# A change to a kernel

A Trainium2 kernel in raw Bass. Each change is traced through the code before it is run; then its result is given, and at the end why.

## The inputs

From the reference program:

~~~python
D_MODEL = 1024
BATCH = 1
SEQ = 512
DEPTH = 1
GRID_W = 64
CTX_LEN = 256
SSD_HEADS = 8
SSD_HEAD_DIM = 64
SSD_INNER = SSD_HEADS * SSD_HEAD_DIM
SSD_STATE = 64
SSD_GROUPS = 2
SSD_CONV = 5
SSD_XBC = SSD_INNER + 2 * SSD_GROUPS * SSD_STATE
SSD_COLS = SSD_INNER + SSD_XBC + 2 * SSD_HEADS
HG_HEADS = 4
HG_DK = 128
HG_DV = 128
HG_INNER = HG_HEADS * HG_DV
HG_COLS = 5 * HG_INNER
D_MIX = SSD_INNER + HG_INNER
IN_COLS = SSD_COLS + HG_COLS
CHUNK = 64
N_EXPERTS = 32
TOP_K = 4
D_FF = D_MODEL
SWIGLU_ALPHA = 1.702
SWIGLU_LIMIT = 7.0
MOE_BLOCK = 128
EPS = 1e-6
kernel_name = 'hybrid_ssd_hgrn2_moe_diffusion_block'
_drawn_inputs = setup_inputs
def setup_inputs(seed: int = 0) -> dict:
    key = jax.random.key(seed)
    ks = jax.random.split(key, 26)
    f32 = jnp.float32
    nrm = lambda k, shape, s: jax.random.normal(k, shape, f32) * s
    dt0 = jnp.exp(jax.random.uniform(ks[10], (DEPTH, 2, SSD_HEADS), f32, math.log(1e-3), math.log(1e-1)))
    return {
        'x': nrm(ks[0], (BATCH, SEQ, D_MODEL), 1.0),
        'c': nrm(ks[1], (BATCH, D_MODEL), 1.0),
        'ctx': nrm(ks[2], (BATCH, CTX_LEN, D_MODEL), 1.0),
        'c_ctx': nrm(ks[3], (D_MODEL,), 1.0),
        'ada_w': nrm(ks[4], (DEPTH, D_MODEL, 6 * D_MODEL), 0.5 * D_MODEL ** -0.5),
        'ada_b': nrm(ks[5], (DEPTH, 6 * D_MODEL), 0.02),
        'mix_pre_norm': 1.0 + nrm(ks[6], (DEPTH, D_MODEL), 0.02),
        'mix_post_norm': 1.0 + nrm(ks[7], (DEPTH, D_MODEL), 0.02),
        'w_in': nrm(ks[8], (DEPTH, D_MODEL, IN_COLS), D_MODEL ** -0.5),
        'w_out': nrm(ks[9], (DEPTH, D_MIX, D_MODEL), D_MIX ** -0.5),
        'ssd_conv_w': nrm(ks[11], (DEPTH, SSD_CONV, SSD_XBC), SSD_CONV ** -0.5),
        'ssd_conv_b': nrm(ks[12], (DEPTH, SSD_XBC), 0.02),
        'ssd_dt_bias': dt0 + jnp.log(-jnp.expm1(-dt0)),
        'ssd_a_log': jnp.log(jax.random.uniform(ks[13], (DEPTH, 2, SSD_HEADS), f32, 1.0, 16.0)),
        'ssd_d': 1.0 + nrm(ks[14], (DEPTH, SSD_HEADS), 0.1),
        'ssd_norm': 1.0 + nrm(ks[15], (DEPTH, SSD_INNER), 0.02),
        'hg_lb': 1.0 + nrm(ks[16], (DEPTH + 1, 2, HG_INNER), 0.1),
        'hg_norm': 1.0 + nrm(ks[17], (DEPTH, HG_INNER), 0.02),
        'ffn_pre_norm': 1.0 + nrm(ks[18], (DEPTH, D_MODEL), 0.02),
        'ffn_post_norm': 1.0 + nrm(ks[19], (DEPTH, D_MODEL), 0.02),
        'router_w': nrm(ks[20], (DEPTH, D_MODEL, N_EXPERTS), D_MODEL ** -0.5),
        'router_b': nrm(ks[21], (DEPTH, N_EXPERTS), 0.01),
        'moe_w1': nrm(ks[22], (DEPTH, N_EXPERTS, D_MODEL, 2 * D_FF), D_MODEL ** -0.5),
        'moe_b1': nrm(ks[23], (DEPTH, N_EXPERTS, 2 * D_FF), 0.02),
        'moe_w2': nrm(ks[24], (DEPTH, N_EXPERTS, D_FF, D_MODEL), D_FF ** -0.5),
        'moe_b2': nrm(ks[25], (DEPTH, N_EXPERTS, D_MODEL), 0.02),
    }
def setup_inputs(seed=0):
    import zlib
    import numpy as np
    out = dict(_drawn_inputs(seed))
    spreads = {}
    factors = {'ctx': 5.511,
     'c_ctx': 6.275,
     'mix_pre_norm': 2.938,
     'mix_post_norm': 3.113,
     'ssd_conv_b': 3.393,
     'ssd_norm': 4.904,
     'hg_lb': 8.0,
     'hg_norm': 5.884,
     'ffn_post_norm': 25.707,
     'router_b': 4.283,
     'moe_b1': 8.0,
     'moe_b2': 8.0,
     'ssd_d': 2.751}
    for name, (base, spread) in spreads.items():
        noise = np.random.default_rng([zlib.crc32(name.encode()), seed]).standard_normal(out[name].shape)
        drawn = base * np.exp(spread * noise) if base else spread * noise
        out[name] = __import__('jax').numpy.asarray(drawn.astype(out[name].dtype))
    for name, factor in factors.items():
        out[name] = (out[name] * factor).astype(out[name].dtype)
    return out
~~~

## The kernel

This version passes the check below. Parts that the changes do not touch are left out, as marked.

~~~python
from contextlib import ExitStack
import numpy as np
import concourse.bass as bass
from concourse import mybir
F32 = mybir.dt.float32
BF16 = mybir.dt.bfloat16
U32 = mybir.dt.uint32
ALU = mybir.AluOpType
ACT = mybir.ActivationFunctionType
AX = mybir.AxisListType.X
P = 128
D = 1024
KD = D // P
SEQ, CTX = 512, 256
GRID_W = 64
ROWS = SEQ // GRID_W
NL, NCX = SEQ // P, CTX // P
NT = NL + NCX
# ... lines 19 to 22 left out
HH, HD = 4, 128
HIN = HH * HD
NE, TOPK, DFF = 32, 4, 1024
# ... lines 26 to 35 left out
CW = CONV - 4
# ... lines 37 to 40 left out
LOADS = [("ada", j) for j in range(4)] + [(n, 0) for n in ("ff", "fb", "q", "v", "xs", "bcd")] + \
# ... lines 42 to 48 left out
TAIL = [("ada", j) for j in range(4, 12)]
OUTS = [(n, t) for t in range(NL) for n in ("out0", "out1")]
UNITS = FIRST + MAIN + BACK1 + TAIL + BACK_G + BACK_Z + OUTS
NU = {u: i for i, u in enumerate(UNITS)}
# ... lines 53 to 56 left out
CC, _o = {}, 0
for _n, _w in (("c", 16), ("mpre", 8), ("fpre", 8), ("cw", 30), ("cb", 6), ("adb", 48)):
    CC[_n] = slice(_o, _o + _w)
    _o += _w
NCC = _o
# ... lines 62 to 67 left out
NSM = RR["gbias"] - RR["snorm"]
# ... lines 69 to 78 left out
    m.append(np.eye(P, dtype=bool))
# ... lines 80 to 111 left out
def program(nc, x, ctx_in, cols, rows, w_ada, w_in, w_out, w_rt, w1, w2, bb, cf_in, cu_in, rc_in, out):
    with ExitStack() as es:
        sems = {}
        def sem(n):
            if n not in sems:
                sems[n] = es.enter_context(nc.semaphore(n))
            return sems[n]
        def sb(n, shape, dt=F32):
            return es.enter_context(nc.sbuf_tensor(n, shape, dt))
        cf = sb("cf", [P, NCF])
        cu = sb("cu", [P, 7, P], U32)
        ident, le, ge, gt, lt, ones, iota = [cf[:, i * P:(i + 1) * P] for i in range(7)]
        colv = sb("colv", [P, NCC])
# ... lines 125 to 134 stand in the diff
        dts = sb("dts", [P, 5, NT, 16])
        ea = sb("ea", [P, 2, NL, HH])
        tot = sb("tot", [P, 3, NL, 16])
        eal = sb("eal", [P, 16])
        ARENA = 48152
        arena = sb("arena", [P, ARENA])
# ... lines 141 to 146 left out
        def at(o, n, pat=None, **kw):
            v = arena[:, o:o + n]
            return v.rearrange(pat, **kw) if pat else v
        HT, W0, LA0, K0, CXR0 = take(KD * 768), take(8192), take(4096), take(4096), take(6 * CW)
        QV0, S0, T0, LB0, HN0 = take(5120), take(4096), take(5632), take(2048), take(4096)
# ... lines 152 to 154 left out
        W = at(W0, 8192, "p (b k n) -> p b k n", b=2, k=KD)
        la = at(LA0, 4096, "p (d c n) -> p d c n", d=2, c=NL)
        kk = at(K0, 4096, "p (d c n) -> p d c n", d=2, c=NL)
        lac = at(CXR0, 2048, "p (d c n) -> p d c n", d=2, c=NCX)
        kc = at(CXR0 + 2048, 2048, "p (d c n) -> p d c n", d=2, c=NCX)
        cv = at(CXR0, 6 * CW, "p (m n) -> p m n", m=6)
        qT = at(QV0, 2048, "p (h t) -> p h t", h=HH)
        vv = at(QV0 + 2048, 3072, "p (c n) -> p c n", c=NT)
        HS = at(S0, 4096, "p (d c n) -> p d c n", d=2, c=NL)
        Gs = at(T0, 1024, "p (d h t) -> p d h t", d=2, h=HH)
        eG = at(T0 + 1024, 1024, "p (d h t) -> p d h t", d=2, h=HH)
        kT = at(T0 + 2048, 1024, "p (d h t) -> p d h t", d=2, h=HH)
        EE = at(T0 + 3072, 2048, "p (b w h t) -> p b w h t", b=2, w=2, h=HH)
        scr = at(T0 + 5120, 512, "p (h t) -> p h t", h=HH)
# ... lines 169 to 178 stand in the diff
        gg = at(K0, 2048, "p (c n) -> p c n", c=NL)
        SS = at(K0 + 2048, 2048, "p (d c n) -> p d c n", d=2, c=NL)
        xs = at(S0, 3072, "p (t n) -> p t n", t=NT)
        Bt = at(S0 + 3072, 768, "p (t n) -> p t n", t=NT)
        vw = at(T0, 1024, "p (b n) -> p b n", b=2)
        CB = at(T0 + 1024, 512, "p (d g t) -> p d g t", d=2, g=SG)
        ES = at(T0 + 1536, 2048, "p (d h t) -> p d h t", d=2, h=SH)
        ys = at(T0 + 3584, 1024, "p (b n) -> p b n", b=2)
        yt = at(T0 + 5120, 512)
        junk2 = at(T0 + 4608, 1024)
        mixT = at(QV0, 4096, "p (k t) -> p k t", k=KD)
        mt = at(S0, 4096, "p (c n) -> p c n", c=NL)
        x1 = at(LA0, 4096, "p (c n) -> p c n", c=NL)
# ... lines 192 to 199 stand in the diff
        M0 = 40960
        xg = at(M0, 1024)
        xgT = at(M0 + 1024, 1024, "p (k t) -> p k t", k=KD)
        xgTL = at(M0 + 1024, 512, "p (k t) -> p k t", k=KD)
        glu, lin, sg = [at(M0 + 2048 + 512 * j, 512) for j in range(3)]
        aT = at(M0 + 3584, 1024, "p (k t) -> p k t", k=KD)
        aTL = at(M0 + 3584, 512, "p (k t) -> p k t", k=KD)
        yv = at(M0 + 4608, 1024)
        bpt = at(M0 + 5632, 1536).bitcast(BF16)
        BIASH, BIASL = slice(0, 3), slice(32, 35)
# ... lines 210 to 251 left out
        ps = [pall[:, b, :] for b in range(8)]
# ... lines 253 to 256 left out
        ada_d = nc.dram_tensor("ada_d", (8, 512), F32, kind="Internal").ap()
# ... lines 258 to 262 left out
        def heads(ap, w=64):
            return ap.unsqueeze(2).to_broadcast([ap.shape[0], ap.shape[1], w])
        def chained(eng):
            n = {}
            def done(ins, s):
                ins.then_inc(sem(s), 1)
                n[s] = n.get(s, 0) + 1
                eng.wait_ge(sem(s), n[s])
            return done
        HSTEPS = [(d, s if d == 0 else NL - 1 - s) for s in range(NL - 1) for d in range(2)]
        STEPS = [(0, 0), (0, 1), (1, 0), (1, 1)] + [s for t in range(NL - 1) for s in ((0, NCX + t), (1, NT - 1 - t))]
        MIXES = [(k, c) for c in range(NL) for k in "oy"]
        slots1 = {}
        _b = BACK1 + TAIL + BACK_G
        for c in range(NL):
            for L in range(7):
                if _b:
                    slots1[c, L] = _b.pop(0)
        block = es.enter_context(nc.Block())
        @block.sync
# ... lines 283 to 330 stand in the diff
            nc.sync.dma_start(mf[:], ada_d.rearrange("a b -> (a b)")[D:3 * D].rearrange("(m p) -> p m", p=P),
                              allow_slow_non_contiguous=True).then_inc(sem("post_in"), 16)
            for h in range(2):
                nc.sync.dma_start(gw[:, h, :], ada_d.rearrange("a (q b) -> q (a b)", q=1)[:, 3 * D * h:3 * D * h + D].to_broadcast([P, D]))\
                  .then_inc(sem("post_in"), 16)
            nc.sync.dma_start(rt, w_rt.rearrange("(k p) e -> p k e", p=P)).then_inc(sem("post_in"), 16)
            o = RR["gbias"]
            nc.sync.dma_start(pst, rows[:, o:o + 4096].rearrange("a (b n) -> a b n", b=4).to_broadcast([P, 4, D]))\
              .then_inc(sem("post_in"), 16)
            nc.sync.dma_start(x1, x.rearrange("(c p) n -> p c n", p=P)).then_inc(sem("res_in"), 16)
            def load_slot(s, e):
                if s < 16:
                    h, k = s % 8 // 4, s % 4
                    src = w1[e, k * 256:(k + 1) * 256, h * 1024:(h + 1) * 1024]
                else:
                    src = w2[e, (s - 16) * 256:(s - 15) * 256, :]
                nc.sync.dma_start(wr[s], src.rearrange("a (k p) n -> p (a k) n", p=P)).then_inc(sem(f"slot_in{s}"), 16)
# ... lines 348 to 352 left out
            sp.wait_ge(sem("unit_done"), NU["z", NL - 1] + 1)
# ... lines 354 to 356 left out
            sp.wait_ge(sem("bias_stored"), 48)
            load_bias_heavy(FIRST_E)
            sp.wait_ge(sem("gw_ready"), 1)
            nc.sync.dma_start(g_d, gw[0:1, 1, :]).then_inc(sem("g_out"), 16)
            for c in range(NL):
                sp.wait_ge(sem("x1_ready"), c + 1)
                nc.sync.dma_start(x1_d[c * P:(c + 1) * P, :], x1[:, c, :]).then_inc(sem("rows_out"), 16)
                sp.wait_ge(sem("xn_ready"), c + 1)
                nc.sync.dma_start(xn_d[c * P:(c + 1) * P, :], x1n[:, c, :]).then_inc(sem("rows_out"), 16)
                if c == 1:
                    sp.wait_ge(sem("unit_done"), len(UNITS))
                    for s in (3, 4, 5, 6, 7, 16, 17, 18, 19):
                        load_slot(s, FIRST_E)
            sp.wait_ge(sem("routed"), 1)
            sp.wait_ge(sem("rows_out"), 32 * NL)
# ... lines 372 to 375 left out
            def load_w1(kind, e, i):
                for s in range(8 * kind, 8 * kind + 8):
                    if i is not None:
                        sp.wait_ge(sem(("heavy_up", "light_up")[kind]), 8 * i + s % 8 + 1)
                    load_slot(s, e)
            def load_w2(e, n):
                for s in range(16, 20):
                    sp.wait_ge(sem("down"), n + s - 15)
# ... lines 384 to 387 left out
            with sp.Fori(0, last) as i:
                el0, eh, el = [expert(2 * i + j) for j in (1, 2, 3)]
                load_w1(0, eh, i)
                sp.wait_ge(sem("bias_free"), 2 * i + 1)
# ... lines 392 to 394 left out
                sp.wait_ge(sem("bias_free"), 2 * i + 2)
# ... lines 396 to 398 left out
            sp.wait_ge(sem("heavy_up"), 8 * blocks)
            nc.sync.dma_start(fx, x1_d.rearrange("(c p) n -> p c n", p=P)).then_inc(sem("res_in"), 16)
            nc.sync.dma_start(gw2, g_d.to_broadcast([P, D])).then_inc(sem("res_in"), 16)
            sp.wait_ge(sem("all_scattered"), 1)
# ... lines 403 to 405 left out
            for c in range(NL):
                if c >= 1:
                    sp.wait_ge(sem("out_ready"), c)
                    nc.sync.dma_start(out[(c - 1) * P:c * P, :], fo[:, (c - 1) % 2]).then_inc(sem(f"out_done{(c - 1) % 2}"), 16)
            sp.wait_ge(sem("out_ready"), NL)
            nc.sync.dma_start(out[(NL - 1) * P:NL * P, :], fo[:, (NL - 1) % 2]).then_inc(sem(f"out_done{(NL - 1) % 2}"), 16)
            sp.wait_ge(sem("out_done0"), 32)
            sp.wait_ge(sem("out_done1"), 32)
        @block.tensor
        def _(pe):
            mm = nc.tensor.matmul
            tp = nc.tensor.transpose
# ... lines 418 to 426 stand in the diff
                if name == "dt":
                    for t in range(NT):
                        for k in range(KD):
                            lhs = hT[:, k, t * P:(t + 1) * P] if t < NCX else hN[:, k, (t - NCX) * P:(t - NCX + 1) * P]
                            last = mm(b[:, t * 16:(t + 1) * 16], lhs, w[:, k, 256:272],
                                      start=k == 0, stop=k == KD - 1)
# ... lines 433 to 441 stand in the diff
                    elif name == "z":
                        o, lhs, rhs = b, hN[:, k, j * P:(j + 1) * P], w[:, k, :]
                    elif name == "q":
                        o, lhs, rhs = b, w[:, k, j * P:(j + 1) * P], hT[:, k, CTX:CTX + SEQ]
                    elif name in ("xl", "bl", "cl"):
                        a = dict(x=j * P, b=0, c=P)[name[0]]
                        o, lhs, rhs = b, w[:, k, a:a + P], hN[:, k, :]
                    elif name in ("xc", "bc"):
                        a = dict(x=j * P, b=0)[name[0]]
                        o, lhs, rhs = b[:, 0:CTX], w[:, k, a:a + P], hT[:, k, 0:CTX]
                    else:
# ... lines 453 to 464 stand in the diff
                pe.wait_ge(sem("x_normed"), t + 1)
                for h in range(2):
                    n = 2 * t + h
                    if n >= 2:
                        pe.wait_ge(sem("h_read"), n - 1)
# ... lines 470 to 493 stand in the diff
            n = 0
            for d in range(2):
                for t in range(NCX):
# ... lines 497 to 505 left out
                for h in range(HH):
                    sl = slice(h * HD, (h + 1) * HD)
# ... lines 508 to 590 left out
            pe.wait_ge(sem("xs_read"), NT)
# ... lines 592 to 623 left out
            def turn_out(n):
# ... lines 625 to 628 left out
                src = osb[:, c] if k == "o" else ys[:, c % 2]
# ... lines 630 to 632 left out
            pe.wait_ge(sem("unit_read"), NU[BACK_Z[-1]] + 1)
            for c in range(NL):
# ... lines 635 to 650 left out
                for g in range(SG):
                    gs = slice(64 * g, 64 * g + 64)
# ... lines 653 to 656 left out
                    turn_out(n)
            turn_out(2 * NL - 1)
            pe.wait_ge(sem("mix_read"), 2 * NL)
# ... lines 660 to 666 stand in the diff
                pe.wait_ge(sem("xn_ready"), c + 1)
                for h in range(2):
                    n = 2 * c + h
                    if n >= 2:
                        pe.wait_ge(sem("hx_read"), n - 1)
                    for m in range(4):
                        last = tp(ps[5 + n % 2][:, m * P:(m + 1) * P], x1n[:, c, (4 * h + m) * P:(4 * h + m + 1) * P], ident)
                    last.then_inc(sem("hx_turned"), 1)
                pe.wait_ge(sem("hx_read"), 2 * (c + 1))
                for k in range(KD):
                    last = mm(ps[3][:, c * NE:(c + 1) * NE], hxT[:, c % 2, k, :], rt[:, k, :], start=k == 0, stop=k == KD - 1)
# ... lines 678 to 707 left out
            pe.sem_inc(sem("act_turned"), 1)
# ... lines 709 to 828 left out
                    down_light(s)
        @block.scalar
        def _(act):
# ... lines 832 to 851 stand in the diff
                elif name == "q":
                    i = A(qT[:, j, :], b, ACT.Silu)
                elif name == "v":
                    i = A(vv[:, j, :], b, ACT.Copy)
                elif name in ("xl", "bl", "cl", "xc", "bc"):
                    m = dict(x=j, b=4, c=5)[name[0]]
                    if m >= 2:
                        act.wait_ge(sem("conv_done"), m - 1)
                    else:
                        act.wait_ge(sem("raw_zeroed"), 1)
                    i = A(raw[:, m % 2, 2:2 + SEQ], b, ACT.Copy) if name[1] == "l" else \
                        A(raw[:, m % 2, 6 + SEQ:6 + SEQ + CTX], b[:, 0:CTX], ACT.Copy)
                elif name == "dt":
                    i = A(dts[:, 0].rearrange("p t n -> p (t n)"), b[:, 0:NT * 16], ACT.Copy)
                elif name == "g":
                    i = A(gg[:, j, :], b, ACT.Silu)
                elif name == "z":
                    i = A(zz[:, j, :], b, ACT.Silu)
                else:
# ... lines 871 to 880 stand in the diff
                    act.wait_ge(sem("h_read"), n + 1)
                    to = hT[:, 4 * h:4 * h + 4, CTX:CTX + SEQ].rearrange("p k (g r) -> p k r g", r=ROWS)
                    src = ps[5 + n % 2].rearrange("p (k r g) -> p k r g", k=4, r=2)
                    for r in range(2):
                        last = A(to[:, :, 2 * c + r, :], src[:, :, r, :], ACT.Copy)
                    last.then_inc(sem("hp_read"), 1)
            square_x(0)
            square_x(1)
            for t in range(NCX, NT):
# ... lines 890 to 915 stand in the diff
                    act.wait_ge(sem("hkw"), n - 1)
                act.wait_ge(sem("hd_done"), n + 1)
                A(tk[:, n % 2, :], ps[3], ACT.Exp).then_inc(sem("hd_exp"), 1)
                n += 1
            for m, (d, c) in enumerate(HSTEPS):
                act.wait_ge(sem("hkw"), min(n - 1, 2 * NCX))
# ... lines 922 to 929 left out
            def sums(c):
                if c:
                    act.wait_ge(sem("e_sub"), 7 * c)
                for d in range(2):
                    act.wait_ge(sem("g_done"), 2 * c + d + 1)
                    A(Gs[:, d].rearrange("p h t -> p (h t)"), ps[3 + d], ACT.Copy).then_inc(sem("g_copied"), 1)
# ... lines 936 to 941 left out
            for c in range(NL):
                for d in range(2):
                    A(eG[:, d].rearrange("p h t -> p (h t)"), ps[3 + d], ACT.Exp).then_inc(sem("g_read"), 1)
                for L in range(8):
# ... lines 946 to 949 left out
                    if c == 2 and L < 6:
                        act.wait_ge(sem("conv_done"), L + 1)
                        A(cv[:, L], cv[:, L], ACT.Silu).then_inc(sem("cv_ready"), 1)
# ... lines 953 to 961 left out
                A(osb[:, c, :], ps[7], ACT.Copy).then_inc(sem("ho_read"), 1)
            act.wait_ge(sem("sdec_done"), 1)
            for d in range(2):
                A(t3[:, :, 8 * d:8 * d + 8], ps[7][:, 48 * d:48 * d + 48].rearrange("p (t n) -> p t n", n=8), ACT.Exp)
                src = ps[7][:, 256 + 32 * d:288 + 32 * d].rearrange("p (c n) -> p c n", n=8)
# ... lines 967 to 971 left out
            for c in range(NL + 1):
# ... lines 973 to 978 left out
                if c:
# ... lines 980 to 982 left out
                    A(ss[:, 2, 3 + c:4 + c], ss[:, 1, 3 + c:4 + c], ACT.Sqrt).then_inc(sem("y_rt"), 1)
                if c < NL:
                    if c:
                        act.wait_ge(sem("mix_ready"), 2 * c - 1)
                    for h in range(HH):
                        sl = slice(h * HD, (h + 1) * HD)
                        done(A(junk2[:, sl], osb[:, c, sl], ACT.Square, accum_out=ss[:, 0, h:h + 1]), "o_sq")
                    act.wait_ge(sem("o_ms"), c + 1)
                    A(ss[:, 2, 0:HH], ss[:, 1, 0:HH], ACT.Sqrt).then_inc(sem("o_rt"), 1)
            outs = list(OUTS)
            read(outs.pop(0))
            read(outs.pop(0))
            for c in range(NL):
                for j, (s, src) in enumerate((("m", mt), ("n", x1))):
                    if s == "m":
                        act.wait_ge(sem("unit_read"), NU["out1", c] + 1)
# ... lines 999 to 1005 stand in the diff
                        read(outs.pop(0))
            act.wait_ge(sem("route_step"), 2)
            A(xrank, ps[1][0:NE, :], ACT.Copy).then_inc(sem("route_kept"), 1)
            act.wait_ge(sem("route_step"), 4)
            A(kmt, ps[4][0:NE, :], ACT.Copy).then_inc(sem("route_kept"), 1)
# ... lines 1011 to 1014 left out
            act.sem_inc(sem("y_ready"), 1)
# ... lines 1016 to 1025 left out
            def gate_heavy(n):
                act.wait_ge(sem("glu_ready"), n)
                A(sg, glu, ACT.Sigmoid, scale=ALPHA).then_inc(sem("sg_ready"), 1)
            def gate_light(n):
                act.wait_ge(sem("glu_ready"), n)
                A(sg[:, 0:256], glu[:, 0:256], ACT.Sigmoid, scale=ALPHA).then_inc(sem("sg_ready"), 1)
            def keep_heavy(hf, n):
                act.wait_ge(sem("act_turned"), n + 1)
                A(aT[:, 4 * hf:4 * hf + 4, :].rearrange("p k t -> p (k t)"), ps[6 + hf], ACT.Copy).then_inc(sem("aT_ready"), 1)
            def keep_light(hf, n):
                act.wait_ge(sem("act_turned"), n + 1)
                A(aTL[:, 4 * hf:4 * hf + 4, :].rearrange("p (g j) t -> p g j t", g=2),
                  ps[6 + hf][:, 0:256].rearrange("p (j g t) -> p g j t", j=2, g=2), ACT.Copy).then_inc(sem("aT_ready"), 1)
# ... lines 1039 to 1041 left out
            with act.Fori(0, blocks) as i:
# ... lines 1043 to 1049 left out
                A(yv, pall[:, 4:6, :].rearrange("p b n -> p (b n)"), ACT.Copy).then_inc(sem("y_ready"), 1)
# ... lines 1051 to 1057 left out
                spread_heavy(1)
                act.wait_ge(sem("down"), 8 * i + 8)
                act.wait_ge(sem("heavy_moved"), i + 2)
                A(yv[:, 0:512], ps[4], ACT.Copy).then_inc(sem("y_ready"), 1)
# ... lines 1062 to 1068 stand in the diff
            tt, ts, stt, cp = nc.vector.tensor_tensor, nc.vector.tensor_scalar, nc.vector.scalar_tensor_tensor, nc.vector.tensor_copy
            done = chained(v)
            def mean(s, col, width, count):
                v.wait_ge(sem(f"{s}_sq"), count * (col.stop - col.start if s == "o" else 1))
# ... lines 1073 to 1087 stand in the diff
                    ks = slice(4 * h, 4 * h + 4)
                    to = hT[:, ks, t * P:(t + 1) * P] if t < NCX else hN[:, ks, (t - NCX) * P:(t - NCX + 1) * P]
                    done(cp(to, ps[5 + (2 * t + h) % 2].rearrange("p (k t) -> p k t", k=4)), "h_read")
            for t in range(NT + 1):
                if t < NT:
# ... lines 1093 to 1131 stand in the diff
                    v.wait_ge(sem("hd_exp"), n + 1)
                    done(tt(kc[:, d, t], kc[:, d, t], tk[:, n % 2], ALU.mult), "hkw")
                    n += 1
                v.wait_ge(sem("hctx_done"), d + 1)
                done(cp(HS[:, d, d * (NL - 1)], ps[4 + d]), "hctx_read")
            for m, (d, c) in enumerate(HSTEPS):
# ... lines 1138 to 1142 left out
                for h in range(HH):
                    sl = slice(h * HD, (h + 1) * HD)
                    last = stt(HS[:, d, c + 1 - 2 * d, sl], HS[:, d, c, sl], ea[:, d, c, h:h + 1], ps[4][:, sl], ALU.mult, ALU.add)
# ... lines 1146 to 1156 left out
            for c in range(NL):
# ... lines 1158 to 1161 left out
                def subtract(L, lv):
# ... lines 1163 to 1174 left out
                    tt(kr, mb, gbr, ALU.subtract).then_inc(sem("e_sub"), 1)
# ... lines 1176 to 1184 left out
                def keep(L, lv):
                    v.wait_ge(sem("level_done"), lv + 1)
                    src = ps[5 + lv % 2].rearrange("p (h t) -> p h t", h=HH)
# ... lines 1188 to 1199 left out
                for L in range(8):
# ... lines 1201 to 1215 left out
                    if (c, L - 1) in slots1 and slots1[c, L - 1] in ready:
                        v.wait_ge(sem("unit_read"), NU[slots1[c, L - 1]] + 1)
# ... lines 1218 to 1220 left out
                if c == 1:
                    v.wait_ge(sem("unit_read"), NU["dt", 0] + 1)
# ... lines 1223 to 1247 left out
            for n, (d, t) in enumerate(STEPS):
# ... lines 1249 to 1255 left out
                else:
                    c = t - NCX
                    to = SS[:, d, c + 1 - 2 * d, :]
# ... lines 1259 to 1264 left out
            def finish_y(c):
# ... lines 1266 to 1268 left out
                v.wait_ge(sem("unit_read"), NU["z", c] + 1)
# ... lines 1270 to 1272 left out
            def finish_o(c):
# ... lines 1274 to 1278 left out
                v.wait_ge(sem("unit_read"), NU["g", c] + 1)
# ... lines 1280 to 1290 left out
            for c in range(NL + 1):
# ... lines 1292 to 1318 left out
                if c < NL:
# ... lines 1320 to 1324 left out
                    for g in range(SG):
                        for d in range(2):
                            o = slice(256 * g, 256 * g + 256)
                            a = 8 * d + 4 * g
                            last = tt(split((y, yt)[d][:, o]), split(ps[7 if g == 0 else 3][:, 256 * d:256 * d + 256]),
                                      heads(tot[:, 2, c, a:a + 4]), ALU.mult)
                    done(last, "v_chain")
                    done(tt(y, y, yt, ALU.add), "v_chain")
                    done(tt(y, y, ps[6], ALU.add), "sy_read")
# ... lines 1334 to 1340 stand in the diff
            done(stt(Af[:], mf[:, 8:16], 1.0, colv[:, CC["fpre"]], ALU.add, ALU.mult), "v_chain")
            v.wait_ge(sem("rc_in"), 16)
            for to, src in ((identb, ident), (leb, le), (onesb, ones), (offH, rcv["offh"]), (offL, rcv["offl"])):
                cp(to, src)
            for to, src in ((rselH, rcv["heavy"]), (rselL, rcv["light"])):
                last = cp(to.rearrange("p c w -> p (c w)"), src)
# ... lines 1347 to 1356 stand in the diff
                    for m in range(4):
                        k = 4 * h + m
                        last = ts(hxT[:, c % 2, k, :], ps[5 + (2 * c + h) % 2][:, m * P:(m + 1) * P], Af[:, k:k + 1],
                                  mf[:, k:k + 1], ALU.mult, ALU.add)
# ... lines 1361 to 1365 left out
                done(cp(topf[:, c], topi[:, c]), "v_chain")
                for k in range(TOPK):
                    last = ts(OH[:, c, k], iota[:, 0:NE], topf[:, c, k:k + 1], None, ALU.is_equal)
# ... lines 1369 to 1378 left out
            done(nc.vector.tensor_reduce(order, cmp, AX, ALU.add), "v_chain")
# ... lines 1380 to 1422 left out
            def swiglu(b, w, n):
# ... lines 1424 to 1426 left out
                ts(g3, u[:, :, :, 0], LIMIT, None, ALU.min).then_inc(sem("glu_ready"), 1)
                ts(l3, u[:, :, :, 1], LIMIT, -LIMIT, ALU.min, ALU.max).then_inc(sem("u_read"), 1)
                v.wait_ge(sem("glu_ready"), n)
                v.wait_ge(sem("u_read"), n)
                stt(l3, l3, 1.0, g3, ALU.add, ALU.mult).then_inc(sem("lin_ready"), 1)
# ... lines 1432 to 1439 left out
            done(nc.vector.tensor_reduce(gsum[:].rearrange("p c a -> p (c a)"), gate[:], AX, ALU.add), "v_chain")
            done(nc.vector.reciprocal(gsum[:], gsum[:]), "v_chain")
            done(tt(gate[:], gate[:], gsum[:].to_broadcast([P, NL, TOPK]), ALU.mult), "v_chain")
            with v.Fori(0, blocks) as i:
                v.wait_ge(sem("heavy_moved"), i + 1)
                v.wait_ge(sem("idx_ready"), 2 * i + 1)
                cp(spH[:], ixH[:, 1:2]).then_inc(sem("sp_ready"), 1)
# ... lines 1447 to 1455 left out
                cp(spL[:], ixL[:, 1:2]).then_inc(sem("sp_ready"), 1)
# ... lines 1457 to 1463 left out
            for c in range(NL):
                v.wait_ge(sem(f"fin_in{c}"), 16)
                if c >= 2:
                    v.wait_ge(sem(f"out_done{c % 2}"), 16)
                o = fo[:, c % 2]
# ... lines 1469 to 1475 stand in the diff
        @block.gpsimd
        def _(pool):
            pool.wait_ge(sem("routed"), 1)
            blocks = pool.value_load(cnt_u[0:1, 0:1], min_val=PAIRS, max_val=NIT - 1)
            pool.sem_inc(sem("heavy_moved"), 1)
            pool.sem_inc(sem("light_moved"), 1)
# ... lines 1482 to 1491 left out
            with pool.Fori(0, blocks) as i:
                pool.wait_ge(sem("idx_ready"), 2 * i + 3)
                pool.wait_ge(sem("xg_turned"), 3 * i + 3)
                pool.sem_inc(sem("moving"), 1)
# ... lines 1496 to 1498 left out
                pool.sem_inc(sem("moving"), 1)
# ... lines 1500 to 1502 left out
                pool.sem_inc(sem("heavy_moved"), 1)
                pool.wait_ge(sem("idx_ready"), 2 * i + 4)
                pool.wait_ge(sem("xg_turned"), 3 * i + 5)
                pool.sem_inc(sem("moving"), 1)
# ... lines 1507 to 1509 left out
                pool.sem_inc(sem("moving"), 1)
# ... lines 1511 to 1513 left out
                pool.sem_inc(sem("light_moved"), 1)
            pool.sem_inc(sem("all_scattered"), 1)
def kernel(x, c, ctx, c_ctx, ada_w, ada_b, mix_pre_norm, mix_post_norm, w_in, w_out, ssd_conv_w, ssd_conv_b, ssd_dt_bias,
# ... lines 1517 to 1528 left out
    rows = np.concatenate([np.asarray(a).reshape(-1) for a in (
# ... lines 1530 to 1532 left out
    cf, cu = consts()
    arrays = dict(x=np.asarray(x)[0], ctx_in=np.asarray(ctx)[0], cols=cols, rows=np.ascontiguousarray(rows),
                  w_ada=np.asarray(ada_w)[0], w_in=np.asarray(w_in)[0], w_out=np.asarray(w_out)[0],
# ... lines 1536 to 1543 left out
~~~

## The check

Each version is built for the chip and then run in the instruction-level simulator with its race detector on. The run must end, and the outputs must be finite and agree with the reference within bounds. A version can fail by a data race, a semaphore race, a deadlock, NaN or inf, wrong values, a read of memory that it has not written, or a refusal by the build. The simulator fills memory that was never written with NaN and refuses most reads of bytes that still belong to an earlier tile.

## Change 1, to the kernel above

~~~diff
--- before.py
+++ after.py
@@ -125,10 +125,10 @@
         rowv = sb("rowv", [P, NSM])
         row = {n: rowv[:, RR[n] - RR["snorm"]:RR[n] - RR["snorm"] + w] for n, w in
                (("snorm", 512), ("hnorm", 512), ("dtb", 16), ("alog", 16), ("dsk", 8), ("rb", 32))}
-        sc = sb("sc", [P, KD, 2])
+        sc = sb("sc", [P, KD, 32])
         mcol = sb("mcol", [P, 16, 2])
         mf = sb("mf", [P, 16])
-        arow2 = sb("arow2", [1, 512])
+        arow = sb("arow", [P, 512])
         Am = sb("Am", [P, KD, 2])
         Af = sb("Af", [P, KD])
         ss = sb("ss", [P, 3, 8])
@@ -169,10 +169,11 @@
         raw = at(LB0, 2 * CONV, "p (b n) -> p b n", b=2)
         lbr = at(LB0, 1024, "p (d n) -> p d n", d=2)
         oml = at(LB0 + 1024, 1024, "p (d n) -> p d n", d=2)
-        xt = at(S0, 2048, "p (b n) -> p b n", b=2)
-        junk = at(T0 + 3072, 1024)
-        lbraw = at(T0, 2048)
-        arow = at(T0 + 4096, 1024, "p (b n) -> p b n", b=2)[0:2]
+        xt = at(S0, 6144, "p (b n) -> p b n", b=NT)
+        junk = at(T0 + 4096, 1024)
+        lbraw = at(T0 + 2048, 2048)
+        adaw = at(LA0, 16384, "p (l k n) -> p l k n", l=4, k=2)
+        Wk = at(W0, 8192, "p (b k n) -> p b k n", b=2, k=2)
         tk = at(T0, 1024, "p (b n) -> p b n", b=2)
         osb = la[:, 0]
         zz = at(LA0 + 2048, 2048, "p (c n) -> p c n", c=NL)
@@ -192,8 +193,8 @@
         pst = at(K0, 4096, "p (a n) -> p a n", a=4)
         x1n = at(K0, 4096, "p (c n) -> p c n", c=NL)
         hxT = at(T0, 2048, "p (b k t) -> p b k t", b=2, k=KD)
-        bsrc = at(LA0, 3072)
-        bparts = at(K0, 4608).bitcast(BF16).rearrange("p (r n) -> p r n", r=3)
+        bsrc = at(S0, 3072)
+        bparts = at(T0, 4608).bitcast(BF16).rearrange("p (r n) -> p r n", r=3)
         WSLOT = [2048 * s for s in range(7)] + [CXR0] + [14336 + 2048 * s for s in range(4)] + [32768 + 2048 * s for s in range(4)] + \
                 [24576 + 2048 * s for s in range(4)]
         wr = [at(o, 2048, "p (k n) -> p k n", k=2) for o in WSLOT]
@@ -283,48 +284,46 @@
         def _(sp):
             nc.sync.dma_start(cf[:], cf_in).then_inc(sem("consts_in"), 16)
             nc.sync.dma_start(colv[:], cols).then_inc(sem("consts_in"), 16)
-            def load_x(t):
-                if t >= 2:
-                    sp.wait_ge(sem("x_turned"), 2 * (t - 1))
-                src = ctx_in[t * P:(t + 1) * P, :] if t < NCX else x[(t - NCX) * P:(t - NCX + 1) * P, :]
-                nc.sync.dma_start(xt[:, t % 2, :], src).then_inc(sem(f"x_in{t % 2}"), 16)
+            def load_x(b):
+                src = ctx_in if b == 0 else x[(b - 1) * 2 * P:b * 2 * P, :]
+                nc.sync.dma_start(xt[:, 2 * b:2 * b + 2, :], src.rearrange("(b p) n -> p b n", p=P)).then_inc(sem(f"x_in{b}"), 16)
             def load(i):
                 name, j = LOADS[i]
-                if i >= 2:
+                if i >= 6:
                     sp.wait_ge(sem("unit_done"), LAST[LOADS[i - 2]] + 1)
                 if name == "ada":
-                    src = w_ada[:, j * 512:(j + 1) * 512]
+                    b, l = j // 4, j % 4
+                    src = w_ada[256 * l:256 * l + 256, 2048 * b:2048 * b + 2048]
+                    to = adaw[:, l] if b == 0 else Wk[:, i % 2]
                 elif name == "out":
                     src = w_out[:, j * 512:(j + 1) * 512]
+                    to = W[:, i % 2]
                 else:
                     src = w_in[:, COL[name][0]:COL[name][0] + COL[name][1]]
-                nc.sync.dma_start(W[:, i % 2, :, 0:src.shape[1]],
-                                  src.rearrange("(k p) n -> p k n", p=P)).then_inc(sem(f"w_in{i % 2}"), 16)
-                if i >= 2 and LOADS[i - 2] in TAIL:
-                    p = LOADS[i - 2][1] - 4
+                    to = W[:, i % 2, :, 0:src.shape[1]]
+                nc.sync.dma_start(to, src.rearrange("(k p) n -> p k n", p=P)).then_inc(sem(f"ada_in{i}" if i in (2, 3) else f"w_in{i % 2}"), 16)
+                if i >= 2 and LOADS[i - 2] in (("ada", 7), ("ada", 11)):
+                    b = LOADS[i - 2][1] // 4 - 1
                     sp.wait_ge(sem("unit_read"), NU[LOADS[i - 2]] + 1)
-                    nc.sync.dma_start(ada_d[p:p + 1, :], arow2[:]).then_inc(sem("ada_out"), 16)
-            load_x(0)
-            load_x(1)
-            load(0)
-            load_x(2)
-            load_x(3)
-            load(1)
-            load_x(4)
-            load_x(5)
+                    for g in range(4):
+                        nc.sync.dma_start(ada_d[4 * b + g:4 * b + g + 1, :], arow[32 * g:32 * g + 1, :]).then_inc(sem("ada_out"), 16)
+            for b in range(NT // 2):
+                load_x(b)
+            for i in range(4):
+                load(i)
             o = RR["snorm"]
+            load(4)
+            sp.wait_ge(sem("x_turned"), 2 * NT)
+            nc.sync.dma_start(lbraw, rows[:, 0:2048].to_broadcast([P, 2048])).then_inc(sem("rows_in"), 16)
             nc.sync.dma_start(bsrc[0:NE, :], bb).then_inc(sem("bias_src"), 16)
-            nc.sync.dma_start(lbraw, rows[:, 0:2048].to_broadcast([P, 2048])).then_inc(sem("rows_in"), 16)
-            load(2)
-            load(3)
-            nc.sync.dma_start(cu[:], cu_in.rearrange("p (m t) -> p m t", m=7)).then_inc(sem("rows_in"), 16)
-            nc.sync.dma_start(rowv[:], rows[:, o:o + NSM].to_broadcast([P, NSM])).then_inc(sem("rows_in"), 16)
-            load(4)
             load(5)
+            nc.sync.dma_start(cu[:], cu_in.rearrange("p (m t) -> p m t", m=7)).then_inc(sem("post_in"), 16)
+            nc.sync.dma_start(rowv[:], rows[:, o:o + NSM].to_broadcast([P, NSM])).then_inc(sem("post_in"), 16)
+            load(6)
             sp.wait_ge(sem("bias_split"), 5)
             for r in range(3):
                 nc.sync.dma_start(bp_d[r], bparts[0:NE, r, :]).then_inc(sem("bias_stored"), 16)
-            for i in range(6, len(LOADS)):
+            for i in range(7, len(LOADS)):
                 load(i)
             sp.wait_ge(sem("mix_read"), 2 * NL)
             sp.wait_ge(sem("ada_out"), 16 * len(TAIL))
@@ -418,9 +417,22 @@
             def unit(u):
                 name, j = u
                 i = AT[group(u)]
-                pe.wait_ge(sem(f"w_in{i % 2}"), 16 * (i // 2 + 1))
-                if NU[u] >= 3:
+                if i in (2, 3):
+                    pe.wait_ge(sem(f"ada_in{i}"), 16)
+                else:
+                    pe.wait_ge(sem(f"w_in{i % 2}"), 16 * max(i // 2, 1))
+                if NU[u] >= 3 and not (name == "ada" and j % 4):
                     pe.wait_ge(sem("unit_read"), NU[u] - 2)
+                if name == "ada":
+                    l = j % 4
+                    b = ps[NU["ada", j - l] % 3]
+                    w = adaw[:, l] if j < 4 else Wk[:, i % 2]
+                    for k in range(2):
+                        for g in range(4):
+                            last = mm(b[32 * g:32 * g + 32, :], sc[:, 2 * l + k, :], w[:, k, g * 512:(g + 1) * 512],
+                                      start=2 * l + k == 0, stop=2 * l + k == KD - 1)
+                    last.then_inc(sem("unit_done"), 1)
+                    return
                 if u == ("xl", 0):
                     pe.wait_ge(sem("hn_mod"), 1)
                 w, b = W[:, i % 2], ps[NU[u] % 3]
@@ -433,9 +445,9 @@
                     last.then_inc(sem("unit_done"), 1)
                     return
                 for k in range(KD):
-                    if name == "ada":
-                        o, lhs, rhs = b[0:2, :], sc[:, k, :], w[:, k, :]
-                    elif name in ("ff", "fb", "v", "g"):
+                    if u == ("ff", 0):
+                        pe.wait_ge(sem("h_mod"), k + 1)
+                    if name in ("ff", "fb", "v", "g"):
                         a = CTX + j * P if j < NL else (j - NL) * P
                         lhs = hT[:, k, a:a + P]
                         o, rhs = b, w[:, k, :]
@@ -453,12 +465,10 @@
                         o, lhs, rhs = b, mixT[:, k, j * P:(j + 1) * P], w[:, k, :]
                     last = mm(o, lhs, rhs, start=k == 0, stop=k == KD - 1)
                 last.then_inc(sem("unit_done"), 1)
-            def ada_turn(j):
-                pe.wait_ge(sem("unit_read"), NU["ada", j] + 1)
-                if j:
-                    pe.wait_ge(sem("arow_read"), j)
+            def ada_turn():
+                pe.wait_ge(sem("unit_read"), 4)
                 for m in range(4):
-                    last = tp(ps[3][:, 2 * m:2 * m + 2], arow[0:2, j % 2, m * P:(m + 1) * P], ident[0:2, 0:2])
+                    last = tp(ps[3][:, m * P:(m + 1) * P], arow[:, m * P:(m + 1) * P], ident)
                 last.then_inc(sem("arow_turned"), 1)
             pe.wait_ge(sem("consts_in"), 32)
             def turn_x(t):
@@ -470,24 +480,14 @@
                     if n - 2 >= 2 * NCX:
                         pe.wait_ge(sem("hp_read"), n - 1 - 2 * NCX)
                     for m in range(4):
-                        last = tp(ps[5 + n % 2][:, m * P:(m + 1) * P], xt[:, t % 2, (4 * h + m) * P:(4 * h + m + 1) * P], ident)
+                        last = tp(ps[5 + n % 2][:, m * P:(m + 1) * P], xt[:, t, (4 * h + m) * P:(4 * h + m + 1) * P], ident)
                     last.then_inc(sem("x_turned"), 1)
-            turn_x(0)
-            turn_x(1)
+            for t in range(NT):
+                turn_x(t)
             pe.wait_ge(sem("sc_ready"), 1)
-            unit(("ada", 0))
-            turn_x(2)
-            turn_x(3)
-            unit(("ada", 1))
-            ada_turn(0)
-            turn_x(4)
-            turn_x(5)
-            unit(("ada", 2))
-            ada_turn(1)
-            unit(("ada", 3))
-            ada_turn(2)
-            ada_turn(3)
-            pe.wait_ge(sem("h_mod"), 1)
+            for l in range(4):
+                unit(("ada", l))
+            ada_turn()
             for u in MAIN:
                 unit(u)
             pe.wait_ge(sem("la_ready"), 2)
@@ -660,7 +660,7 @@
             outs = list(OUTS)
             for _ in range(4):
                 unit(outs.pop(0))
-            pe.wait_ge(sem("post_in"), 80)
+            pe.wait_ge(sem("post_in"), 112)
             for c in range(NL):
                 for _ in range(min(2, len(outs))):
                     unit(outs.pop(0))
@@ -832,20 +832,21 @@
             A = nc.scalar.activation
             done = chained(act)
             act.wait_ge(sem("consts_in"), 32)
-            A(sc[:].rearrange("p k s -> p (k s)"), colv[:, CC["c"]], ACT.Silu).then_inc(sem("sc_ready"), 1)
+            act.wait_ge(sem("sc_zeroed"), 1)
+            A(sc[:, :, 0:2], colv[:, CC["c"]].rearrange("p (k s) -> p k s", s=2), ACT.Silu).then_inc(sem("sc_ready"), 1)
             def read(u):
                 name, j = u
                 act.wait_ge(sem("unit_done"), NU[u] + 1)
                 b = ps[NU[u] % 3]
                 if name == "ada":
-                    if j >= 4:
-                        if j > 4:
-                            act.wait_ge(sem("ada_out"), 16 * (j - 4))
-                        i = A(arow2[:], b[0:1, :], ACT.Copy)
-                    else:
-                        if j >= 2:
-                            act.wait_ge(sem("arow_turned"), j - 1)
-                        i = A(arow[:, j % 2, :], b[0:2, :], ACT.Copy)
+                    if j % 4 != 3:
+                        act.sem_inc(sem("unit_read"), 1)
+                        return
+                    if j > 3:
+                        act.wait_ge(sem("arow_turned"), 1)
+                    if j > 7:
+                        act.wait_ge(sem("ada_out"), 16 * 4)
+                    i = A(arow[:], ps[NU["ada", j - 3] % 3], ACT.Copy)
                 elif name in ("ff", "fb"):
                     d = int(name == "fb")
                     i = A(kk[:, d, j, :] if j < NL else kc[:, d, j - NL, :], b, ACT.Sigmoid)
@@ -871,10 +872,10 @@
                     i = A(mt[:, j, (name == "out1") * 512:(name == "out1") * 512 + 512], b, ACT.Copy)
                 i.then_inc(sem("unit_read"), 1)
             def square_x(t):
-                act.wait_ge(sem(f"x_in{t % 2}"), 16 * (t // 2 + 1))
-                done(A(junk, xt[:, t % 2, :], ACT.Square, accum_out=ss[:, 0, t:t + 1]), "x_sq")
-                act.wait_ge(sem("x_ms"), t + 1)
-                A(ss[:, 2, t:t + 1], ss[:, 1, t:t + 1], ACT.Sqrt).then_inc(sem("x_rt"), 1)
+                act.wait_ge(sem(f"x_in{t // 2}"), 16)
+                done(A(junk, xt[:, t, :], ACT.Square, accum_out=ss[:, 0, t:t + 1]), "r_sq")
+                act.wait_ge(sem("r_ms"), t + 1)
+                A(ss[:, 2, t:t + 1], ss[:, 1, t:t + 1], ACT.Sqrt).then_inc(sem("r_rt"), 1)
             def order_x(t):
                 for h in range(2):
                     n, c = 2 * t + h, t - NCX
@@ -890,26 +891,22 @@
                 square_x(t)
                 if t > NCX:
                     order_x(t - 1)
-                if t == 3:
-                    read(("ada", 0))
-                if t == 5:
-                    read(("ada", 1))
             order_x(NT - 1)
-            read(("ada", 2))
-            read(("ada", 3))
-            act.wait_ge(sem("lb_diff"), 1)
-            A(lbr.rearrange("p d n -> p (d n)"), lbraw[:, 0:1024], ACT.Sigmoid).then_inc(sem("sc_ready"), 1)
+            for l in range(4):
+                read(("ada", l))
             act.wait_ge(sem("am_ready"), 1)
             act.wait_ge(sem("h_read"), 2 * NT)
             for k in range(KD):
                 last = A(hN[:, k, :], hN[:, k, :], ACT.Identity, bias=mcol[:, k, 0:1], scale=Am[:, k, 0:1])
             last.then_inc(sem("hn_mod"), 1)
-            act.wait_ge(sem("bias_stored"), 48)
+            act.wait_ge(sem("lb_diff"), 1)
+            A(lbr.rearrange("p d n -> p (d n)"), lbraw[:, 0:1024], ACT.Sigmoid).then_inc(sem("sc_ready"), 1)
             for u in MAIN:
                 read(u)
             act.wait_ge(sem("f_ready"), 2 * NT)
             A(at(LA0, 4096), at(LA0, 4096), ACT.Ln).then_inc(sem("la_ready"), 1)
             A(at(CXR0, 2048), at(CXR0, 2048), ACT.Ln).then_inc(sem("la_ready"), 1)
+            act.wait_ge(sem("bias_stored"), 48)
             n = 0
             for _ in range(2 * NCX):
                 if n >= 2:
@@ -999,7 +996,7 @@
                     if s == "n":
                         act.wait_ge(sem("x1_ready"), c + 1)
                     done(A(junk2, src[:, c, :], ACT.Square, accum_out=ss[:, 0, c:c + 1]), "r_sq")
-                    act.wait_ge(sem("r_ms"), 2 * c + j + 1)
+                    act.wait_ge(sem("r_ms"), NT + 2 * c + j + 1)
                     A(ss[:, 2, c:c + 1], ss[:, 1, c:c + 1], ACT.Sqrt).then_inc(sem("r_rt"), 1)
                     if s == "m" and outs:
                         read(outs.pop(0))
@@ -1062,7 +1059,7 @@
             for c in range(NL):
                 act.wait_ge(sem("f_sum"), c + 1)
                 done(A(junk2, fo[:, c % 2], ACT.Square, accum_out=ss[:, 0, c:c + 1]), "r_sq")
-                act.wait_ge(sem("r_ms"), 2 * NL + c + 1)
+                act.wait_ge(sem("r_ms"), NT + 2 * NL + c + 1)
                 A(ss[:, 2, c:c + 1], ss[:, 1, c:c + 1], ACT.Sqrt).then_inc(sem("r_rt"), 1)
         @block.vector
         def _(v):
@@ -1073,15 +1070,11 @@
                 done(ts(ss[:, 1, col], ss[:, 0, col], 1.0 / width, EPS, ALU.mult, ALU.add), f"{s}_ms")
                 v.wait_ge(sem(f"{s}_rt"), count)
                 done(nc.vector.reciprocal(ss[:, 1, col], ss[:, 2, col]), "v_chain")
+            v.memset(sc[:], 0.0).then_inc(sem("sc_zeroed"), 1)
             v.memset(ones3[:], 1.0)
-            def modulation(j):
-                v.wait_ge(sem("arow_turned"), j + 1)
-                s = slice(4 * j, 4 * j + 4)
-                adb = colv[:, CC["adb"]][:, s]
-                done(tt(mcol[:, s, :], ps[3][:, 0:8].rearrange("p (m s) -> p m s", s=2), heads(adb, 2), ALU.add), "arow_read")
             def norm_x(t):
-                mean("x", slice(t, t + 1), D, t + 1)
-                done(ts(xt[:, t % 2, :], xt[:, t % 2, :], ss[:, 1, t:t + 1], None, ALU.mult), "x_normed")
+                mean("r", slice(t, t + 1), D, t + 1)
+                done(ts(xt[:, t, :], xt[:, t, :], ss[:, 1, t:t + 1], None, ALU.mult), "x_normed")
             def store_x(t):
                 for h in range(2):
                     v.wait_ge(sem("x_turned"), 2 * t + h + 1)
@@ -1093,39 +1086,44 @@
                     norm_x(t)
                 if t:
                     store_x(t - 1)
-            v.wait_ge(sem("bias_src"), 16)
-            b = bsrc[0:NE, :]
-            for r in range(3):
-                done(cp(bparts[0:NE, r, :], b), "bias_split")
-                if r < 2:
-                    done(tt(b, b, bparts[0:NE, r, :], ALU.subtract), "bias_split")
-            v.wait_ge(sem("rows_in"), 48)
-            done(tt(lbraw[:, 0:1024], lbraw[:, 0:1024], lbraw[:, 1024:2048], ALU.subtract), "lb_diff")
-            for j in range(4):
-                modulation(j)
+            v.wait_ge(sem("arow_turned"), 1)
+            done(tt(mcol[:].rearrange("p (g m) s -> p g m s", g=4),
+                    ps[3].rearrange("p (m g z) -> p g m z", m=4, g=4)[:, :, :, 0:2],
+                    colv[:, CC["adb"]][:, 0:16].rearrange("p (g m) -> p g m", g=4).unsqueeze(3).to_broadcast([P, 4, 4, 2]), ALU.add), "v_chain")
             v.wait_ge(sem("consts_in"), 32)
             done(stt(Am[:], mcol[:, 8:16, :], 1.0, heads(colv[:, CC["mpre"]], 2), ALU.add, ALU.mult), "am_ready")
             v.wait_ge(sem("hp_read"), 2 * NL)
             for k in range(KD):
                 for s, o in ((1, hT[:, k, 0:CTX]), (0, hT[:, k, CTX:CTX + SEQ])):
                     last = ts(o, o, Am[:, k, s:s + 1], mcol[:, k, s:s + 1], ALU.mult, ALU.add)
-            last.then_inc(sem("h_mod"), 1)
+                last.then_inc(sem("h_mod"), 1)
+            v.wait_ge(sem("rows_in"), 16)
+            done(tt(lbraw[:, 0:1024], lbraw[:, 0:1024], lbraw[:, 1024:2048], ALU.subtract), "lb_diff")
             v.wait_ge(sem("sc_ready"), 2)
             done(ts(oml, lbr, -1.0, 1.0, ALU.mult, ALU.add), "v_chain")
+            def split_bias(n):
+                b, r = bsrc[0:NE, :], n // 2
+                if n == 0:
+                    v.wait_ge(sem("bias_src"), 16)
+                if n % 2 == 0:
+                    done(cp(bparts[0:NE, r, :], b), "bias_split")
+                else:
+                    done(tt(b, b, bparts[0:NE, r, :], ALU.subtract), "bias_split")
             for u in MAIN:
                 if u[0] in ("ff", "fb"):
                     d, j = int(u[0] == "fb"), u[1]
                     v.wait_ge(sem("unit_read"), NU[u] + 1)
-                    if j == 0:
-                        v.wait_ge(sem("bias_stored"), 48)
                     kd, ld = (kk[:, d, j], la[:, d, j]) if j < NL else (kc[:, d, j - NL], lac[:, d, j - NL])
                     done(tt(ld, kd, oml[:, d], ALU.mult), "v_chain")
                     done(tt(ld, ld, lbr[:, d], ALU.add), "v_chain")
                     done(ts(kd, ld, -1.0, 1.0, ALU.mult, ALU.add), "f_ready")
+                    if d == 0 and j < 5:
+                        split_bias(j)
                 elif u[0] == "q":
                     v.wait_ge(sem("unit_read"), NU[u] + 1)
                     done(ts(qT[:, u[1]], qT[:, u[1]], HD ** -0.5, None, ALU.mult), "v_chain")
             done(v.memset(raw, 0.0), "raw_zeroed")
+            v.wait_ge(sem("post_in"), 32)
             n = 0
             for d in range(2):
                 for t in range(NCX):
@@ -1334,7 +1332,7 @@
                     for n in range(max(2 * c - 1, 0), 2 * c + 1):
                         store_out(n)
             store_out(2 * NL - 1)
-            v.wait_ge(sem("post_in"), 80)
+            v.wait_ge(sem("post_in"), 112)
             done(tt(gw, gw, pst[:, 0:2], ALU.add), "v_chain")
             done(tt(gw, gw, pst[:, 2:4], ALU.mult), "gw_ready")
             done(tt(mf[:], mf[:], colv[:, CC["adb"]][:, 24:40], ALU.add), "v_chain")
@@ -1347,10 +1345,10 @@
             done(last, "v_chain")
             v.wait_ge(sem("res_in"), 16)
             for c in range(NL):
-                mean("r", slice(c, c + 1), D, 2 * c + 1)
+                mean("r", slice(c, c + 1), D, NT + 2 * c + 1)
                 done(stt(mt[:, c], mt[:, c], ss[:, 1, c:c + 1], gw[:, 0], ALU.mult, ALU.mult), "v_chain")
                 done(tt(x1[:, c], x1[:, c], mt[:, c], ALU.add), "x1_ready")
-                mean("r", slice(c, c + 1), D, 2 * c + 2)
+                mean("r", slice(c, c + 1), D, NT + 2 * c + 2)
                 done(ts(x1n[:, c], x1[:, c], ss[:, 1, c:c + 1], None, ALU.mult), "xn_ready")
                 for h in range(2):
                     v.wait_ge(sem("hx_turned"), 2 * c + h + 1)
@@ -1469,7 +1467,7 @@
                 done(ts(o, fin[c][:, 0], gate[:, c, 0:1], None, ALU.mult), "v_chain")
                 for k in range(1, TOPK):
                     done(stt(o, fin[c][:, k], gate[:, c, k:k + 1], o, ALU.mult, ALU.add), "f_sum" if k == TOPK - 1 else "v_chain")
-                mean("r", slice(c, c + 1), D, 2 * NL + c + 1)
+                mean("r", slice(c, c + 1), D, NT + 2 * NL + c + 1)
                 v.wait_ge(sem("res_in"), 48)
                 done(stt(o, o, ss[:, 1, c:c + 1], gw2, ALU.mult, ALU.mult), "v_chain")
                 done(tt(o, o, fx[:, c], ALU.add), "out_ready")
~~~

### Trace

1. Hunks in order.
- Tiles: `sc` grows to 32 columns, `arow` becomes `[P, 512]` and `arow2` goes.
- Views: `xt` holds all six row tiles; `junk` and `lbraw` move; `adaw` and `Wk` are new; `bsrc` and `bparts` move to `S0` and `T0`.
- `sp`: x loads go in pairs; ada loads take 256 rows by 2048 columns; `load` waits only from `i >= 6`; semaphores are `ada_in2`, `ada_in3`, `w_in0`, `w_in1`; `cu` and `rowv` move to `post_in`.
- `pe`: an ada unit accumulates across four loads into four quadrants of one bank; there is one `ada_turn`; all `turn_x` come first; `h_mod` counts by k.
- `act`: ada reads are mostly bare `sem_inc`; squares use `r_*`; the `bias_stored` wait moves.
- `v`: `sc` memset, one modulation instruction, `split_bias` inside MAIN, `NT` offsets, `post_in` 32 and 112.

2. Arena layout. `hT` takes 6144, so W0=6144, LA0=14336, K0=18432, CXR0=22528. `ARENA` 48152 minus the later takes (5120+4096+5632+2048+4096=20992) puts QV0 at 27160, S0 at 32280, T0 at 36376, LB0 at 42008.
- `adaw` is 14336..30720, below S0.
- `xt` is 32280..38424, `lbraw` 38424..40472, `junk` 40472..41496. These are disjoint.
- `bsrc` is 32280..35352, over `xt` tiles 0 to 2. Its load follows `sp.wait_ge(sem("x_turned"), 2 * NT)`, so every transpose that read `xt` has completed. Closed.
- `bparts` is 36376..40984, over `xt` tiles 4 and 5, `lbraw` and part of `junk`. Does `split_bias` destroy `lbraw` early? The vector queue first waits `sc_ready` 2, which the Sigmoid that reads `lbraw` raises. The squares into `junk` were waited through `r_sq`. Closed.
- `tk` at T0 overwrites `bparts`; `act.wait_ge(sem("bias_stored"), 48)` stands before its first write. Closed.

3. Ada arithmetic. `sc[:, :, 0:2]` is written after `sc_zeroed`, so all 32 stationary columns are defined. Outputs start at partitions 0, 32, 64 and 96, legal column tiles. Does the start flag of one g clear another? The Trainium skill's PSUM page makes the clear per bank and 32-partition quadrant, so four groups in four quadrants are independent. Load l=0 starts, l=3 k=1 stops.
The transpose puts feature `g*512+m*128+p` at column `m*128+32g+z`; the vector view `(m g z)` taken as `g m z` lands it in `mcol[4g+m]`. Correct.

4. Banks. `ada` 0 to 3 use `ps[0]`. `ff` 0 is unit 4 in `ps[1]`, unit 5 is in `ps[2]`, unit 6 returns to `ps[0]` after `unit_read` 4, the real copy into `arow`. For a tail group starting at n, unit n+4 has bank (n+1)%3, and n+6 waits for `unit_read` n+4. The intended counts protect the bank.

5. Statistics. `square_x` raises `r_sq` to 6; the later waits use `NT + 2*c + 1`, the first being 7, and the final ones `NT + 2*NL + c + 1`, from 15. `r_sq` and `r_rt` come from activations and `r_ms` from the vector queue. Consistent.
`post_in` gets 2 early DMAs and 5 late ones: 32 and 112. The late ones follow `mix_read`, long after the vector wait for 32. Closed.
`ada_out` gets 8 DMAs, 128 = 16*len(TAIL). `h_mod` rises to 8, and unit `ff` 0 waits k+1 for each k. Closed.

6. Load semaphores. The new line is `f"ada_in{i}" if i in (2, 3) else f"w_in{i % 2}"`, so `w_in0` takes load(0), load(4), load(6) and `w_in1` takes load(1), load(5), load(7).
The consumer waits `16 * max(i // 2, 1)`: unit ada 0 waits `w_in0` 16, ada 1 waits `w_in1` 16, `ff` waits `w_in0` 32, `fb` `w_in1` 32, `q` `w_in0` 48. The totals agree.

7. Can load(4) be in flight while `pe` still waits for load(0)? `sp` runs `for i in range(4): load(i)` and then `load(4)`. The guard is `if i >= 6`, so i=4 waits on nothing. The `x_turned` wait stands after `load(4)`.
So load(0) (ada rows 0..255) and load(4) (`ff` weights) are both outstanding, each adding 16 to `w_in0`. The PE wait for ada 0 is `w_in0 >= 16`, to be satisfied by load(0) alone.

8. Does queue order rescue it? Both are issued from `sp`. The Trainium skill's DMA page says completion is not FIFO per issuing engine, and that two in-flight DMAs on one semaphore let a wait pass before the first has landed; it asks for one semaphore per in-flight slot. Eight increments of load(0) with eight of load(4) give 16. Then ada 0 reads `adaw[:, 0]` unfinished. No line orders the increment by load(4) after the PE wait. Before the change `i >= 2` made load(2) wait for `unit_done` of load(0), which kept the two apart. The suspicion stands.

9. `w_in1`: load(5) comes after `x_turned` 12. Does that order it after the PE wait for load(1)? `x_turned` 12 is raised by the last transpose, whereas `unit(("ada", 1))` comes later on `pe`. Transposes do not depend on load(1). So load(5) is likewise unordered with `w_in1 >= 16`. The same fault, second instance.
load(6) waits for `unit_done` of `ff`, which follows ada 0 and the `ff` wait on PE; clean from there on.

10. `unit_read` mixes `act.sem_inc(sem("unit_read"), 1)` with activation increments. The PSUM page says a sequencer-only increment waits for dispatch, not completion. After ada 7's copy into `arow`, the `sem_inc` for ada 8 has its `unit_done` wait in front but no wait that covers that copy. PE's ada 8 wait is `NU-2`, which does not require ada 7's read. So `sp`'s wait for `NU[ada 7] + 1` before storing `arow` might be met by ada 8's increment. This is possible, later, and of the same kind. For the first group the three bare increments precede the copy, and `ada_turn` needs all four unless a later increment arrives; the next read is an in-order activation. Clean there.

11. Deadlock? `pe` finishes all `turn_x` with vector and act advancing tile by tile; the first ada units need `sc_ready` 1 and their loads; `bias_split` 5 is reached inside `ff`, whose load(4) is already issued; `load(6)` needs `ff` done. No cycle in the printed lines.

12. Weighing. Layout, banks, arithmetic and counts hold. What fails is ordering on semaphores: load(0) with load(4) on `w_in0` is unordered whatever the schedule, met at the first ada unit; load(1) with load(5) follows; the `unit_read` mix is a later possibility. Had completions been delivered whole and in order, values would be right, so the forecast is a report by the race check on the semaphore rather than wrong numbers or a hang.

Verdict before the run: it fails with a semaphore race (chance of passing: 14 in 100).

### Result

The version failed with a semaphore race.

~~~text
SemaphoreRace: PE (I-605) waits for semaphore $104 w_in0 >= 16, which can be met by SP (I-57) (incremented it to 16) and also by SP (I-61) (incremented it to 32): on hardware the wait may pass after either.
~~~

## Trying a fix

Steps 7 and 8 found it: PE (I-605) is ada 0's wait for `w_in0 >= 16`, SP (I-57) is load(0), SP (I-61) is load(4). Paired ada loads on the two ada semaphores, awaited at 32, also cure step 9; step 10's bare `unit_read` increments need a wait for earlier reads.

~~~diff
--- before.py
+++ after.py
@@ -302,5 +302,5 @@
                     src = w_in[:, COL[name][0]:COL[name][0] + COL[name][1]]
                     to = W[:, i % 2, :, 0:src.shape[1]]
-                nc.sync.dma_start(to, src.rearrange("(k p) n -> p k n", p=P)).then_inc(sem(f"ada_in{i}" if i in (2, 3) else f"w_in{i % 2}"), 16)
+                nc.sync.dma_start(to, src.rearrange("(k p) n -> p k n", p=P)).then_inc(sem(f"ada_in{i // 2}" if i < 4 else f"w_in{i % 2}"), 16)
                 if i >= 2 and LOADS[i - 2] in (("ada", 7), ("ada", 11)):
                     b = LOADS[i - 2][1] // 4 - 1
@@ -418,8 +418,8 @@
                 name, j = u
                 i = AT[group(u)]
-                if i in (2, 3):
-                    pe.wait_ge(sem(f"ada_in{i}"), 16)
+                if i < 4:
+                    pe.wait_ge(sem(f"ada_in{i // 2}"), 32)
                 else:
-                    pe.wait_ge(sem(f"w_in{i % 2}"), 16 * max(i // 2, 1))
+                    pe.wait_ge(sem(f"w_in{i % 2}"), 16 * (i // 2 - 1))
                 if NU[u] >= 3 and not (name == "ada" and j % 4):
                     pe.wait_ge(sem("unit_read"), NU[u] - 2)
@@ -841,4 +841,6 @@
                 if name == "ada":
                     if j % 4 != 3:
+                        if NU[u]:
+                            act.wait_ge(sem("unit_read"), NU[u])
                         act.sem_inc(sem("unit_read"), 1)
                         return
~~~

Loads 0 and 1 bring `ada_in0` to 32, loads 2 and 3 bring `ada_in1` to 32, and each wait asks for the full total, so neither load can stand in for the other. Loads 4 and 5 start `w_in0` and `w_in1` at 16. The number of semaphores stays as in the failing version. The `unit_read` wait counts only earlier increments of its own queue. Left-out waits or a hidden race remain the risk. Chance of passing: 80 in 100.

The patched version passed the check.

The run confirms that the patched version clears the reported race and that its counts agree; it was not run on a chip. The patch cures the fault and keeps the early loads. It also asks for more than the fault needs: ada 0 now also waits for load(1), and ada 2 for load(3), because each pair shares one semaphore awaited at 32. The `unit_read` hunk was not run alone, so the need for it is not proven.

## Why change 1 failed

The rule comes from the Trainium skill's DMA page: issue order is not completion order, and two DMAs in flight on one semaphore can fill each other's count. So a chip can be harmed too: ada 0 may read `adaw[:, 0]` before all of it has landed. Before the change, the guard `if i >= 2` held each later load until `unit_done` showed the buffer's previous load consumed.

The trace in hindsight. The forecast was right. Steps 7 and 8 decided it, and they hold.

Step 9's second pair was not reported; the patched version separates it, because load(1) now counts on `ada_in0` and load(5) on `w_in1`. Step 10's doubt about bare `unit_read` increments was not reported either. The patched version puts `act.wait_ge(sem("unit_read"), NU[u])` before them, which orders each bare increment after the reads counted before it.

One clause of step 4 is false for the tail group that begins at ada 4: its unit n+6 is ada 10, and `not (name == "ada" and j % 4)` lets ada 10 start with no wait on `unit_read`. The bank is still safe there, because ada 8 to 11 share a different bank from ada 4 to 7. Step 2 rests on the left-out `take`, and steps 4 and 11 partly on left-out unit lists.

To carry over. When a load's guard is loosened so that more DMAs are in flight, check for every wait on their semaphore that each later DMA on it is issued only after that wait has passed or after the DMAs that the wait counts have completed, unless the wait counts that DMA too; otherwise separate the semaphores and recount the waits.
